# A change to a kernel

A Trainium2 kernel in Tile for eight cores. Each change is traced through the code before it is run; then its result is given, and at the end why.

## The inputs

From the reference program:

~~~python
D_MODEL = 2048
BATCH = 1
SEQ = 256
DEPTH = 2
N_A_LAYERS = DEPTH // 2
N_B_LAYERS = DEPTH - N_A_LAYERS
EPS = 1e-6
GLA_HEADS = 4
GLA_KEY_DIM = D_MODEL // 2
GLA_VAL_DIM = D_MODEL
GLA_HEAD_K = GLA_KEY_DIM // GLA_HEADS
GLA_HEAD_V = GLA_VAL_DIM // GLA_HEADS
GLA_GATE_RANK = 16
GLA_GATE_NORMALIZER = 16.0
GLA_CHUNK = 64
MOBA_HEADS = 16
MOBA_HEAD_DIM = D_MODEL // MOBA_HEADS
MOBA_BLOCK = 256
MOBA_TOPK = 3
MOBA_Q_CHUNK = 32
REL_BUCKETS = 32
REL_MAX_DISTANCE = 128
FFN_HIDDEN = ((8 * D_MODEL // 3 + 255) // 256) * 256
CONV_WIDTH = 3
kernel_name = "yoco_gla_moba_convffn_t5bias"
_drawn_inputs = setup_float32
def setup_float32(seed: int = 0) -> dict:
    key = jax.random.key(0)
    ks = jax.random.split(key, 21)
    f32 = jnp.float32
    def nrm(k, shape, scale):
        return jax.random.normal(k, shape, f32) * scale
    def gain(k, shape):
        return 1.0 + 0.02 * jax.random.normal(k, shape, f32)
    D, KD, VD, R = D_MODEL, GLA_KEY_DIM, GLA_VAL_DIM, GLA_GATE_RANK
    HD = MOBA_HEADS * MOBA_HEAD_DIM
    F = FFN_HIDDEN
    return {
        "x": nrm(ks[0], (BATCH, SEQ, D), 1.0),
        "gla_norm": gain(ks[1], (N_A_LAYERS, D)),
        "gla_w_in": nrm(ks[2], (N_A_LAYERS, D, 2 * KD + 2 * VD), D ** -0.5),
        "gla_gk_w1": nrm(ks[3], (N_A_LAYERS, D, R), D ** -0.5),
        "gla_gk_w2": nrm(ks[4], (N_A_LAYERS, R, KD), R ** -0.5),
        "gla_gk_b": nrm(ks[5], (N_A_LAYERS, KD), 0.1),
        "gla_o_norm": gain(ks[6], (N_A_LAYERS, GLA_HEAD_V)),
        "gla_w_out": nrm(ks[7], (N_A_LAYERS, VD, D), VD ** -0.5),
        "kv_norm": gain(ks[8], (D,)),
        "kv_w": nrm(ks[9], (D, 2 * HD), D ** -0.5),
        "k_norm_w": gain(ks[10], (MOBA_HEAD_DIM,)),
        "moba_norm": gain(ks[11], (N_B_LAYERS, D)),
        "moba_w_q": nrm(ks[12], (N_B_LAYERS, D, HD), D ** -0.5),
        "moba_q_norm": gain(ks[13], (N_B_LAYERS, MOBA_HEAD_DIM)),
        "moba_w_out": nrm(ks[14], (N_B_LAYERS, HD, D), HD ** -0.5),
        "rel_bias": nrm(ks[15], (REL_BUCKETS, MOBA_HEADS), 0.2),
        "ffn_norm": gain(ks[16], (DEPTH, D)),
        "ffn_w_up": nrm(ks[17], (DEPTH, D, 2 * F), D ** -0.5),
        "ffn_conv_w": nrm(ks[18], (DEPTH, CONV_WIDTH, 2 * F), CONV_WIDTH ** -0.5),
        "ffn_conv_b": nrm(ks[19], (DEPTH, 2 * F), 0.02),
        "ffn_w_down": nrm(ks[20], (DEPTH, F, D), F ** -0.5),
    }
def setup_float32(seed=0):
    import zlib
    import numpy as np
    out = dict(_drawn_inputs(seed))
    spreads = {}
    factors = {'gla_o_norm': 4.389,
     'kv_norm': 8.0,
     'k_norm_w': 8.0,
     'moba_norm': 8.0,
     'moba_q_norm': 8.0,
     'ffn_norm': 3.051,
     'ffn_conv_b': 3.02,
     'rel_bias': 3.101}
    for name, (base, spread) in spreads.items():
        noise = np.random.default_rng([zlib.crc32(name.encode()), seed]).standard_normal(out[name].shape)
        drawn = base * np.exp(spread * noise) if base else spread * noise
        out[name] = __import__('jax').numpy.asarray(drawn.astype(out[name].dtype))
    for name, factor in factors.items():
        out[name] = (out[name] * factor).astype(out[name].dtype)
    return out
def setup_inputs():
    return {k: jnp.asarray(v).astype(jnp.bfloat16) for k, v in setup_float32(0).items()}
~~~

## The kernel

This version passes the check below. Parts that the changes do not touch are left out, as marked.

~~~python
import math
import ml_dtypes
import numpy as np
import concourse.bass as bass
from concourse import mybir
ACT = mybir.ActivationFunctionType
ALU = mybir.AluOpType
AX = mybir.AxisListType
BF = mybir.dt.bfloat16
F32 = mybir.dt.float32
HF = mybir.dt.float16
G8 = [list(range(8))]
C8 = ("core_a", "core_b", "hbm")
EPS = 1e-6
H = 128
FH = 704
def input_shard_spec():
    return {
        "gla_gk_w2": (None, None, ("core_a", "core_b")),
        "gla_gk_b": (None, ("core_a", "core_b")),
        "gla_o_norm": (None, "hbm"),
        "gla_w_out": (None, None, C8),
# ... lines 23 to 43 left out
def kernel(tc, ins, outs):
    nc = tc.nc
    out = outs[0]
    mm = nc.tensor.matmul
    V, S, P = nc.vector, nc.scalar, nc.gpsimd
    oh_d = nc.inline_tensor(_bucket_table(), name="oh_tab")
# ... lines 50 to 54 left out
    with ExitStack() as st:
        cst = st.enter_context(tc.sbuf_pool(name="cst", bufs=1))
        wp = st.enter_context(tc.sbuf_pool(name="wp", bufs=1))
        wk = st.enter_context(tc.sbuf_pool(name="wk", bufs=2))
        rcv = st.enter_context(tc.sbuf_pool(name="rcv", bufs=1))
        ps = st.enter_context(tc.psum_pool(name="ps", bufs=1))
        drp = st.enter_context(tc.tile_pool(name="drp", bufs=1, space=bass.MemoryType.DRAM))
        st.enter_context(tc.manual_schedule())
        oall = [rcv.tile([128, 8, 2, H], HF, name=f"oall{i}") for i in range(2)]
        hall = [rcv.tile([128, 8, 2, H], HF, name=f"hall{i}") for i in range(2)]
        o5 = [rcv.tile([128, 8, 2, H], HF, name=f"o5{i}") for i in range(2)]
        hid1 = [rcv.tile([128, 8, 3, H], HF, name=f"hid1{i}") for i in range(2)]
        hid2 = [rcv.tile([128, 8, 3, H], HF, name=f"hid2{i}") for i in range(2)]
# ... lines 68 to 70 left out
        ssr = [rcv.tile([128, 8, 1], F32, name=f"ssr{i}") for i in range(8)]
        idf = cst.tile([128, 128], F32, name="idf")
        P.memset(idf[:], 1.0)
        P.affine_select(out=idf[:], in_=idf[:], pattern=[[1, 128]], compare_op=ALU.is_equal, fill=0.0, base=0, channel_multiplier=-1)
        idb = cst.tile([128, 128], BF, name="idb")
        V.tensor_copy(idb[:], idf[:])
        idh = cst.tile([128, 128], HF, name="idh")
        V.tensor_copy(idh[:], idf[:])
        x = ins["x"]
        xb = wp.tile([128, 5, 2048], BF, name="xb", tag="wd")
        xt = [xb[:, i, :] for i in range(2)]
        xw = [xb[:, 2 + i, :].bitcast(HF).rearrange("p (j t) -> p j t", j=16) for i in range(2)]
        w1 = cst.tile([128, 16, 16], BF, name="w1")
        gnorm = cst.tile([128, 16], BF, name="gnorm")
        nc.sync.dma_start(out=xt[0], in_=x[0, 0:H, :])
        nc.scalar.dma_start(out=xt[1], in_=x[0, H:2 * H, :])
        for i in range(2):
            if i == 0:
                nc.scalar.dma_start(out=gnorm[:], in_=ins["gla_norm"][0, :].rearrange("(p j) -> p j", p=128))
                nc.scalar.dma_start(out=w1[:], in_=ins["gla_gk_w1"][0, :, :].rearrange("(p j) r -> p j r", p=128))
        pid = nc.sync.partition_id()
        head = nc.sync.snap(pid // 2)
        w2 = cst.tile([17, 256], BF, name="w2")
        nc.scalar.dma_start(out=w2[0:16, :], in_=ins["gla_gk_w2"][0, :, :])
        nc.scalar.dma_start(out=w2[16:17, :], in_=ins["gla_gk_b"][0:1, :])
        warm = cst.tile([1, 1], F32, name="warm")
        V.memset(warm[:], 0.0)
        S.activation(warm[:], warm[:], ACT.Exp)
        shared = [t[:] for t in (*oall, *hall, *o5, *hid1, *hid2, *ssr)]
        cc = st.enter_context(tc.collective(replica_groups=G8, shared_outs=shared, sems=32))
        sems = list(cc.sems)
        def bcast(dst, src, a2a=False):
            s = sems.pop(0)
            if a2a:
                n = cc.remote_dma_broadcast_einops(dst, src, remote_sem=s, rearrange="R p S f -> S p R f")
            else:
                n = cc.remote_dma_broadcast_einops(dst, src, remote_sem=s, repeat="R p f -> S p R f")
            cc.wait_inc(s, n, acquire=[dst])
        def w8(nm):
            return wp.tile([128, 16, 256], BF, name=nm, tag="w8", bufs=5)
        wi = ins["gla_w_in"]
        def load_in(nm, off):
            t = w8(nm)
            nc.sync.dma_start(out=t[:], in_=wi[0, :, bass.ds(off, 256)].rearrange("(p j) c -> p j c", p=128))
            return t
        wv = wp.tile([128, 16, 272], BF, name="wv", tag="up01")
        for kh in range(2):
            js = slice(kh * 8, kh * 8 + 8)
            nc.sync.dma_start(out=wv[:, js, 0:256], in_=wi[0, :, bass.ds(pid * 256 + 2048, 256)].rearrange("(p j) c -> p j c", p=128)[:, js, :])
        wq = load_in("wq", head * 256)
        wkk = load_in("wkk", head * 256 + 1024)
        wg = load_in("wg", pid * 256 + 4096)
        vec = cst.tile([12, 128], BF, name="vec")
        relb = cst.tile([33, 2], BF, name="relb")
        V.memset(relb[:], 1.0)
        oht = cst.tile([33, 384], BF, name="oht")
        pmask = cst.tile([128, 8], F32, name="pmask")
        nc.sync.dma_start(out=pmask[:], in_=pm_d[bass.ds(pid, 1), :].partition_broadcast(128))
        xs = cst.tile([128, 2, 256], BF, name="xs")
        nc.sync.dma_start(out=xs[:], in_=x[0, :, bass.ds(pid * 256, 256)].rearrange("(i p) c -> p i c", p=128))
        cvw = cst.tile([16, FH], BF, name="cvw")
        for au in range(2):
            cs = bass.ds(pid * FH + au * 8 * FH, FH)
            nc.sync.dma_start(out=cvw[au * 8:au * 8 + 6, :], in_=ins["ffn_conv_w"][:, :, cs].rearrange("l t c -> (l t) c"))
            nc.sync.dma_start(out=cvw[au * 8 + 6:au * 8 + 8, :], in_=ins["ffn_conv_b"][:, cs])
        def gate(d, g):
            if g is not None:
                tc.add_manual_dep(d.ins, g.ins.name, mybir.DependencyInfo(mybir.DependencyClass.Sync, mybir.DependencyReason.DATA), reason="pace")
        def load_w8(nm, src, g=None):
            t = w8(nm)
            d = nc.sync.dma_start(out=t[:], in_=src.rearrange("(k p) c -> p k c", p=128))
            gate(d, g)
            return t
        CW = (384, 320)
        def up_tiles(L):
            return {(au, ci): wp.tile([128, 16, 384 if (au, ci) != (1, 1) else 320], BF, name=f"up{L}{au}{ci}", tag=f"up{au}{ci}")
                    for ci in range(2) for au in range(2)}
        def up_piece(L, up, n, g=None):
            ci, au, kh = n // 4, (n // 2) % 2, n % 2
            w = CW[ci]
            src = ins["ffn_w_up"][L, kh * 1024:(kh + 1) * 1024, bass.ds(pid * FH + (au * 8 * FH + ci * 384), w)]
            d = nc.sync.dma_start(out=up[au, ci][:, kh * 8:(kh + 1) * 8, 0:w], in_=src.rearrange("(k p) c -> p k c", p=128))
            gate(d, g)
        def load_down(L, g=None):
            if L == 0:
                t = wp.tile([128, 5, 2048], BF, name="wd0", tag="wd")
                th = th0
                wsrc = ins["ffn_w_down"]
                for j in range(5):
                    d = nc.sync.dma_start(out=t[:, j, :], in_=wsrc[0, bass.ds(pid * FH + j * 128, 128), :])
                    gate(d, g)
                nc.sync.dma_start(out=th[64:128, :], in_=wsrc[0, bass.ds(pid * FH + 640, 64), :])
                return t, th
            t = wp.tile([128, 8, 5, 256], BF, name=f"wd{L}", tag="wd")
            th = wp.tile([128, 8, 256], BF, name=f"wdh{L}", tag="wdh")
            cs = bass.ds(pid * 256, 256)
            for c in range(8):
                d = nc.sync.dma_start(out=t[:, c, :, :], in_=ins["ffn_w_down"][L, c * FH:c * FH + 640, cs].rearrange("(j p) n -> p j n", p=128))
                gate(d, g)
            d = nc.sync.dma_start(out=th[64:128, :, :], in_=ins["ffn_w_down"][L, :, cs].rearrange("(c r) n -> r c n", r=FH)[640:704, :, :])
            return t, th
        onf = cst.tile([128, 128], F32, name="onf")
        V.memset(onf[:], 1.0)
        onb = cst.tile([128, 128], BF, name="onb")
        V.memset(onb[:], 1.0)
        nhalf = cst.tile([128, 1], F32, name="nhalf")
        V.memset(nhalf[:], -0.5)
        th0 = wp.tile([128, 2048], BF, name="wdh0", tag="wdh")
        V.memset(th0[0:64, :], 0.0)
        smask = cst.tile([128, 4, 64], F32, name="smask")
# ... lines 181 to 183 left out
        for i in range(2):
            t = cst.tile([17, 128], HF, name=f"tsb{i}")
            V.memset(t[:], 1.0)
            tsb.append(t)
        def mmt(shape, dt=F32, nm="mm"):
            return ps.tile(shape, dt, name=nm, tag="mm", bufs=5)
        def smt(shape, dt=F32, nm="sm"):
            return ps.tile(shape, dt, name=nm, tag="sm", bufs=3)
        def bc2(ap, n):
            return ap.unsqueeze(1).to_broadcast([128, n, ap.shape[-1]])
        def bcast_col(col, nm):
            dg = wk.tile([128, 128], F32, name="dg", tag="dg")
            V.tensor_scalar(dg[:], idf[:], col, None, ALU.mult)
            p = smt([128, 128], nm="bcp")
            mm(p[:], onf[:], dg[:], start=True, stop=True)
            return p
# ... lines 200 to 203 left out
        cw = cst.tile([128, 6, 16], F32, name="cw")
        h = cst.tile([128, 2, 256], F32, name="h")
        rtok = []
        for i in range(2):
            ss = wk.tile([128, 1], F32, name="xss")
            S.activation(xb[:, 4, :], xt[i], ACT.Square, accum_out=ss[:])
            for b in range(2):
                pt = ps.tile([128, 8, 128], BF, name="ptr", tag="mm", bufs=5)
                xv = xt[i].rearrange("t (p j) -> t p j", j=16)
                for j in range(8):
                    nc.tensor.transpose(pt[:, j, :], xv[:, :, b * 8 + j], idb[:])
                V.tensor_tensor(xw[i][:, b * 8:(b + 1) * 8, :], pt[:], gnorm[:, b * 8:(b + 1) * 8].unsqueeze(2).to_broadcast([128, 8, 128]), ALU.mult)
            ms = wk.tile([128, 1], F32, name="xms")
            P.tensor_scalar(ms[:], ss[:], 1.0 / 2048, EPS, ALU.mult, ALU.add)
            rs = cst.tile([128, 1], F32, name=f"xrs{i}")
            P.tensor_tensor(rs[:], ms[:], nhalf[:], ALU.pow)
            rtok.append(rs)
        for r0, r1, ap in ((0, 2, ins["gla_o_norm"][0, :]), (6, 8, ins["ffn_norm"][0, :]), (2, 4, ins["kv_norm"][:]),
                           (4, 6, ins["moba_norm"][0, :]), (8, 10, ins["ffn_norm"][1, :]), (10, 11, ins["k_norm_w"][:]),
                           (11, 12, ins["moba_q_norm"][0, :])):
            P.dma_start(out=vec[r0:r1, :], in_=ap.rearrange("(m p) -> m p", p=128))
        P.dma_start(out=relb[0:32, :], in_=ins["rel_bias"][:, :])
        P.dma_start(out=oht[:], in_=oh_d[:, :])
        vt = []
        tkt = []
        for i in range(2):
            p = mmt([128, 272], nm="pv")
            for j in range(16):
                mm(p[:], xw[i][:, j, :], wv[:, j, :], start=(j == 0), stop=(j == 15))
            v = cst.tile([128, 256], HF, name=f"vt{i}", tag=f"gv{i}")
            S.activation(v[:], p[:, 0:256], ACT.Copy, scale=rtok[i][:])
            vt.append(v)
            t = wk.tile([128, 16], HF, name="tkt")
            V.tensor_scalar(t[:], p[:, 256:272], rtok[i][:], None, ALU.mult)
            tkt.append(t)
        def t_tok(i):
            pt = smt([16, 128], HF, nm="tps")
            nc.tensor.transpose(pt[:], tkt[i][:], idh[:])
            V.tensor_copy(tsb[i][0:16, :], pt[:])
        t_tok(0)
        def proj_T(w, i, nm, mid=None):
            p = mmt([128, 2, 128], nm=nm)
            for m in range(2):
                for j in range(16):
                    mm(p[:, m, :], w[:, j, m * 128:(m + 1) * 128], xw[i][:, j, :], start=(j == 0), stop=(j == 15))
                if mid is not None and m == 0:
                    mid()
            return p
        gke = []
        pgs = []
        def gk_start(i):
            pg = smt([128, 2, 128], nm="gkp")
            for m in range(2):
                mm(pg[:, m, :], w2[:, m * 128:(m + 1) * 128], tsb[i][:], start=True, stop=True)
            e = wk.tile([128, 256], F32, name="gke", tag="s0")
            pgf = pg[:].rearrange("p m t -> p (m t)")
            S.activation(e[:], pgf, ACT.Abs)
            S.activation(e[:], e[:], ACT.Exp, scale=-1.0)
            gke.append(e)
            pgs.append(pgf)
        def gk_mid():
            t_tok(1)
            gk_start(0)
        pqs = [proj_T(wq, 0, "pq", gk_mid)]
        gk_start(1)
        rbc = []
        for i in range(2):
            bp = bcast_col(rtok[i][:], "rb")
            rb = cst.tile([128, 128], F32, name=f"rbc{i}", tag=f"gr{i}")
            V.tensor_copy(rb[:], bp[:])
            rbc.append(rb)
        pqs.append(proj_T(wq, 1, "pq"))
        for i in range(2):
            S.activation(gke[i][:], gke[i][:], ACT.Ln, bias=1.0)
        fq, fi, fe, dch = [], [], [], []
        for i in range(2):
            ls = wk.tile([128, 256], F32, name="gkls", tag="s1")
            V.scalar_tensor_tensor(ls[:], pgs[i], 0.0, gke[i][:], ALU.min, ALU.subtract)
            b = wk.tile([128, 4, 64], F32, name="gkb", tag="s2")
            V.tensor_tensor_scan(b[:].rearrange("p c t -> p (c t)"), smask[:].rearrange("p c t -> p (c t)"), ls[:], 0.0, ALU.mult, ALU.add)
            d = wk.tile([128, 4, 64], F32, name="gkd", tag="s3")
            V.tensor_tensor(d[:], b[:, :, 63:64].to_broadcast([128, 4, 64]), b[:], ALU.subtract)
            eb = wk.tile([128, 2, 128], F32, name=f"eb{i}", tag="s5")
            S.activation(eb[:].rearrange("p m (c t) -> p (m c) t", c=2), b[:], ACT.Exp, scale=1.0 / 16)
            en = wk.tile([128, 2, 128], F32, name=f"en{i}", tag="s6")
            S.activation(en[:].rearrange("p m (c t) -> p (m c) t", c=2), b[:], ACT.Exp, scale=-1.0 / 16)
            ee = wk.tile([128, 2, 128], F32, name=f"ee{i}", tag="s7")
            S.activation(ee[:].rearrange("p m (c t) -> p (m c) t", c=2), d[:], ACT.Exp, scale=1.0 / 16)
            dc = cst.tile([128, 2, 2], F32, name=f"dc{i}")
            V.tensor_copy(dc[:], eb[:].rearrange("p m (c t) -> p m c t", c=2)[:, :, :, 63])
            rb2 = bc2(rbc[i][:], 2)
            V.scalar_tensor_tensor(eb[:], eb[:], 1.0 / 16, rb2, ALU.mult, ALU.mult)
            P.tensor_tensor(en[:], en[:], rb2, ALU.mult)
            P.tensor_tensor(ee[:], ee[:], rb2, ALU.mult)
            fq.append(eb)
            fi.append(en)
            fe.append(ee)
            dch.append(dc)
        qd, KA, KB = [], [], []
        KE = cst.tile([128, 2, 128], F32, name="KE", tag="g0")
        QX = cst.tile([128, 2, 128], F32, name="QX", tag="g1")
        for i in range(2):
            pq = pqs[i]
            q = cst.tile([128, 2, 128], F32, name=f"qd{i}")
            V.tensor_tensor(q[:], pq[:], fq[i][:], ALU.mult)
            qd.append(q)
            if i == 1:
                P.tensor_copy(QX[:, :, 0:64], q[:, :, 0:64])
                P.tensor_tensor(QX[:, :, 64:128], q[:, :, 64:128], dch[1][:, :, 0:1].to_broadcast([128, 2, 64]), ALU.mult)
        for i in range(2):
            pk = proj_T(wkk, i, "pk")
            ka = cst.tile([128, 2, 128], F32, name=f"KA{i}", tag=f"ga{i}")
            kb = cst.tile([128, 2, 128], F32, name=f"KB{i}")
            V.memset(ka[:, :, 64:128], 0.0)
            V.tensor_tensor(ka[:, :, 0:64], pk[:, :, 0:64], fi[i][:, :, 0:64], ALU.mult)
            V.tensor_tensor(kb[:, :, 64:128], pk[:, :, 64:128], fi[i][:, :, 64:128], ALU.mult)
            V.tensor_tensor(kb[:, :, 0:64], pk[:, :, 0:64], fe[i][:, :, 0:64], ALU.mult)
            if i == 0:
                V.tensor_tensor(KE[:, :, 64:128], pk[:, :, 64:128], fe[i][:, :, 64:128], ALU.mult)
                P.tensor_tensor(KE[:, :, 0:64], kb[:, :, 0:64], dch[0][:, :, 1:2].to_broadcast([128, 2, 64]), ALU.mult)
            KA.append(ka)
            KB.append(kb)
        vecs = cst.tile([128, 12], F32, name="vecs")
        qnw = cst.tile([128, 1], F32, name="qnw")
        onw = cst.tile([128, 2], F32, name="onw")
        def small_vecs():
            pvv = smt([128, 12], BF, nm="pvec")
            nc.tensor.transpose(pvv[:], vec[:], idb[0:12, 0:12])
            V.tensor_copy(vecs[:], pvv[:])
            V.tensor_scalar(qnw[:], vecs[:, 11:12], 128.0 ** -0.5, None, ALU.mult)
            V.tensor_scalar(onw[:], vecs[:, 0:2], 0.5, None, ALU.mult)
            for i in range(2):
                pxs = smt([128, 2, 128], BF, nm="pxs")
                for m in range(2):
                    nc.tensor.transpose(pxs[:, m, :], xs[:, i, m * 128:(m + 1) * 128], idb[:])
                V.tensor_copy(h[:, :, i * H:(i + 1) * H], pxs[:])
        bias = cst.tile([128, 2, 256], BF, name="bias")
        skew = cst.tile([128, 2, 384], BF, name="skew", tag="ga0")
        def build_bias():
            rbl = cst.tile([33, 2, 128], BF, name="rbl")
            V.tensor_copy(rbl[:], relb[:].unsqueeze(2).to_broadcast([33, 2, 128]))
            for hd in range(2):
                pb = smt([128, 384], nm="pb")
                mm(pb[:], rbl[:, hd, :], oht[:], start=True, stop=True)
                V.tensor_copy(skew[:, hd, :], pb[:])
        def load_bias():
            scr = drp.tile([2, 128 * 384], BF, name="scr")
            nc.sync.dma_start(out=scr[:, :].rearrange("h (q j) -> q h j", j=384), in_=skew[:])
            nc.sync.dma_start(out=bias[:], in_=scr[:, 127:127 + 128 * 383].rearrange("h (q j) -> q h j", j=383)[:, :, 0:256])
        def conv_params():
            pcw = smt([128, 6, 16], BF, nm="pcw")
            for j in range(5):
                nc.tensor.transpose(pcw[:, j, :], cvw[:, j * 128:(j + 1) * 128], idb[0:16, 0:16])
            pcw2 = smt([128, 2, 16], BF, nm="pcw2")
            nc.tensor.transpose(pcw2[:, 0, :], cvw[:, 576:704], idb[0:16, 0:16])
            nc.tensor.transpose(pcw2[0:64, 1, :], cvw[:, 640:704], idb[0:16, 0:16])
            V.tensor_copy(cw[:, 0:5, 0:8], pcw[:, 0:5, 0:8])
            V.tensor_scalar(cw[:, 0:5, 8:16], pcw[:, 0:5, 8:16], 0.5, None, ALU.mult)
            V.tensor_copy(cw[0:64, 5, 0:8], pcw2[0:64, 1, 0:8])
            V.tensor_scalar(cw[64:128, 5, 0:8], pcw2[64:128, 0, 8:16], 0.5, None, ALU.mult)
        def gla_scores(i, mid=None):
            p = mmt([128, 2, 128], nm="pS")
            for j in range(2):
                mm(p[:, 0, 0:64], KA[i][:, j, :], qd[i][:, j, 0:64], start=(j == 0), stop=(j == 1))
            for j in range(2):
                mm(p[:, 0, 64:128], KB[i][:, j, :], qd[i][:, j, 64:128], start=(j == 0), stop=(j == 1))
            a = cst.tile([128, 128], HF, name=f"att{i}")
            S.copy(a[:], p[:, 0, :])
            P.affine_select(out=a[:], in_=a[:], pattern=[[1, 128]], compare_op=ALU.is_ge, fill=0.0, base=0, channel_multiplier=-1)
            ax = None
            if mid is not None:
                mid()
            if i == 1:
                for j in range(2):
                    mm(p[:, 1, :], KE[:, j, :], QX[:, j, :], start=(j == 0), stop=(j == 1))
                ax = cst.tile([128, 128], HF, name="attx")
                S.copy(ax[:], p[:, 1, :])
            return a, ax
        def gla_out(i, a, ax):
            p = mmt([128, 2, 128], nm="pO")
            for m in range(2):
                if i == 1:
                    mm(p[:, m, :], vt[0][:, m * 128:(m + 1) * 128], ax[:], start=True, stop=False)
                mm(p[:, m, :], vt[i][:, m * 128:(m + 1) * 128], a[:], start=(i == 0), stop=True)
            sq = wk.tile([128, 2, 128], BF, name="osq", tag="s3")
            S.activation(sq[:], p[:], ACT.Square)
            return p, sq
        def col_sum(sq, nm):
            p = smt([128, 1], nm="cs")
            for m in range(2):
                mm(p[:], sq[:, m, :], onb[:, 0:1], start=(m == 0), stop=(m == 1))
            r = wk.tile([128, 1], F32, name="csr")
            d = V.tensor_copy(r[:], p[:])
            return r, d
        ssi = [0]
        def send_ss(rd):
            r, _ = rd
            t = ssr[ssi[0]]
            ssi[0] += 1
            bcast(t[:], r[:])
            return t
        def proj_g(pgt, i, m):
            for j in range(16):
                mm(pgt[:, m, :], wg[:, j, m * 128:(m + 1) * 128], xw[i][:, j, :], start=(j == 0), stop=(j == 15))
        def gla_gate(pgt, p, i):
            g = wk.tile([128, 2, 128], F32, name="gg", tag="s0")
            V.tensor_tensor(g[:], pgt[:], bc2(rbc[i][:], 2), ALU.mult)
            e = wk.tile([128, 2, 128], F32, name="ge", tag="s1")
            S.activation(e[:], g[:], ACT.Tanh, scale=0.5)
            V.scalar_tensor_tensor(e[:], e[:], 1.0, g[:], ALU.add, ALU.mult)
            o = wk.tile([128, 2, 128], F32, name="og", tag="s4")
            for m in range(2):
                V.scalar_tensor_tensor(o[:, m, :], e[:, m, :], onw[:, m:m + 1], p[:, m, :], ALU.mult, ALU.mult)
            return o
        def gla_rstd(sr):
            tmp = wk.tile([128, 8], F32, name="ptmp")
            V.tensor_tensor(tmp[:], sr[:].rearrange("p r o -> p (r o)"), pmask[:], ALU.mult)
            s1 = wk.tile([128, 1], F32, name="ps1")
            V.reduce_sum(s1[:], tmp[:], AX.X)
            V.tensor_scalar(s1[:], s1[:], 1.0 / 512, EPS, ALU.mult, ALU.add)
            P.tensor_tensor(s1[:], s1[:], nhalf[:], ALU.pow)
            return s1
        def gla_send(s1, o, i):
            bp = bcast_col(s1[:], "ob")
            pl = wk.tile([128, 2, 128], HF, name="opl", tag="s7")
            d = V.tensor_tensor(pl[:], o[:], bc2(bp[:], 2), ALU.mult)
            bcast(oall[i][:].rearrange("p c m t -> p c (m t)"), pl[:].rearrange("p m t -> p (m t)"))
            return d
        pgA = mmt([128, 2, 128], nm="pgt")
        proj_g(pgA, 0, 0)
        small_vecs()
        conv_params()
        aA, _ = gla_scores(0)
        proj_g(pgA, 0, 1)
        pA, sqA = gla_out(0, aA, None)
        oA = gla_gate(pgA, pA, 0)
        cA = []
        def mid_a():
            cA.append(col_sum(sqA, "o"))
            cA.append(send_ss(cA[0]))
        aB, axB = gla_scores(1, mid_a)
        rA, srA = cA
        pgB = mmt([128, 2, 128], nm="pgt")
        proj_g(pgB, 1, 0)
        pB, sqB = gla_out(1, aB, axB)
        s1A = gla_rstd(srA)
        dA = gla_send(s1A, oA, 0)
        proj_g(pgB, 1, 1)
        rB = col_sum(sqB, "o")
        srB = send_ss(rB)
        oB = gla_gate(pgB, pB, 1)
        s1B = gla_rstd(srB)
        dB = gla_send(s1B, oB, 1)
        wo = load_w8("wo", ins["gla_w_out"][0, :, :])
        up0 = up_tiles(0)
        for n in range(4):
            up_piece(0, up0, n)
        up_piece(0, up0, 4, rA[1])
        up_piece(0, up0, 5, rB[1])
        up_piece(0, up0, 6, dB)
        def resid_send(p, i, sends):
            sl = slice(i * H, (i + 1) * H)
            V.tensor_tensor(h[:, :, sl], p, h[:, :, sl], ALU.add)
            first = None
            for n, (dst, vi) in enumerate(sends):
                pl = wk.tile([128, 2, 128], HF, name="hpl", tag="s6" if n == 0 else "s5")
                S.activation(pl[:, 0, :], h[:, 0, sl], ACT.Copy, scale=vecs[:, vi:vi + 1])
                d = V.tensor_scalar(pl[:, 1, :], h[:, 1, sl], vecs[:, vi + 1:vi + 2], None, ALU.mult)
                first = first or d
                bcast(dst[:].rearrange("p c m t -> p c (m t)"), pl[:].rearrange("p m t -> p (m t)"))
            sq = wk.tile([128, 2, 128], BF, name="hsq", tag="s7")
            S.activation(sq[:], h[:, :, sl], ACT.Square)
            return sq, d
        def out_proj(w, src, i, nm, mid=None):
            p = mmt([128, 2, 128], nm=nm)
            for m in range(2):
                for k in range(16):
                    mm(p[:, m, :], w[:, k, m * 128:(m + 1) * 128], src[i][:, k // 2, k % 2, :], start=(k == 0), stop=(k == 15))
                if mid is not None and m == 0:
                    mid()
            return p
        def tok_stat(ssx):
            s1 = wk.tile([128, 1], F32, name="ts1", bufs=4)
            V.reduce_sum(s1[:], ssx[:].rearrange("p r o -> p (r o)"), AX.X)
            V.tensor_scalar(s1[:], s1[:], 1.0 / 2048, EPS, ALU.mult, ALU.add)
            return s1
        def tok_rstd(ms):
            rs = wk.tile([128, 1], F32, name="trs", bufs=4)
            P.tensor_tensor(rs[:], ms[:], nhalf[:], ALU.pow)
            return rs
# ... lines 494 to 497 left out
        def ss_a():
            ssx[0] = send_ss(col_sum(sqa, "h"))
        pb_ = out_proj(wo, oall, 1, "pwo", ss_a)
        sqb, gB = resid_send(pb_[:], 1, [(hall[1], 6)])
        hbuf = cst.tile([128, 11, 2 + 256], HF, name="hbuf")
        V.memset(hbuf[:, :, 0:2], 0.0)
        class Up:
            def __init__(self, L, i, up, send):
                self.L, self.i, self.up, self.send = L, i, up, send
                self.rb = wk.tile([128, 128], F32, name="frb", tag="frb")
                self.pay = [wk.tile([128, 3, 128], HF, name=f"hp{k}", tag=f"s{4 + k}") for k in range(2)]
                self.lo = 2 + i * H
                self.pend = None
                self.last = None
                self.ps = {}
            def stats(self):
                rs = tok_rstd(tok_stat(ssx[self.i]))
                bp = bcast_col(rs[:], "fb")
                S.copy(self.rb[:], bp[:])
            def wcol(self, j, au, t):
                L = self.L
                if j == 5:
                    au = 0
                c = au * 8 + (L * 3 + t if t < 3 else 6 + L)
                return cw[:, j, c:c + 1]
            def mm(self, j, hook=None):
                i, up = self.i, self.up
                p = mmt([128, 2, 128], nm="pup")
                ci, o = j // 3, (j % 3) * 128
                na = 2 if j < 5 else 1
                for au in range(na):
                    w = 128
                    for k in range(16):
                        mm(p[:, au, :], up[au, ci][:, k, o:o + w], hall[i][:, k // 2, k % 2, :], start=(k == 0), stop=(k == 15))
                    if hook is not None and au == 0:
                        hook()
                self.ps[j] = p
            def ew(self, j):
# ... lines 536 to 538 left out
                acc = wk.tile([128, 2, 128], F32, name="acc", tag=f"s{j % 2}")
# ... lines 540 to 543 left out
                if na == 2:
                    u0 = wk.tile([128, 128], F32, name="u0", tag="s7")
# ... lines 546 to 553 left out
                si = wk.tile([128, 2, 128], F32, name="si", tag="s2")
# ... lines 555 to 578 left out
        def ss_b():
            csb.append(col_sum(sqb, "h"))
            ssx[1] = send_ss(csb[-1])
            if len(csb) == 1:
                up_piece(0, up0, 7, csb[0][1])
                load_bias()
        def run_up(seq):
            prev = None
            for u, j, hook in seq:
                u.mm(j, hook)
                if prev is not None:
                    prev[0].ew(prev[1])
                prev = (u, j)
            prev[0].ew(prev[1])
        def uh_copy():
            V.tensor_copy(up0[0, 1][:, :, 320:384], up0[1, 1][:, :, 256:320])
        def stats_a():
            uA.stats()
            lw["wd"] = load_down(0)
            lw["kvk"] = load_w8("wkvk", ins["kv_w"][:, bass.ds(pid * 256, 256)])
            lw["kvv"] = load_w8("wkvv", ins["kv_w"][:, bass.ds(pid * 256 + 2048, 256)])
            lw["qq"] = load_w8("wqq", ins["moba_w_q"][0, :, :])
            lw["mo"] = load_w8("wmo", ins["moba_w_out"][0, :, :])
# ... lines 602 to 626 left out
        def sum8(i):
            p = mmt([128, 2, 128], nm="ps8")
            for r in range(8):
                mm(p[:].rearrange("p m t -> p (m t)"), idh[:], dnr[i][:, r, :], start=(r == 0), stop=(r == 7))
            return p
# ... lines 632 to 635 left out
        def hookD():
            p = sum8(0)
            st2[0] = resid_send(p[:], 0, [(hall[0], 2), (oall[0], 4)])
        kB = down0(uB, 1, hookD)
        ssx[0] = send_ss(col_sum(st2[0][0], "h"))
        kn = cst.tile([128, 2, 256], HF, name="kn", tag="g0")
# ... lines 642 to 645 left out
        def pr(p, o, w, src, i):
            for k in range(16):
                mm(p[:], src[i][:, k // 2, k % 2, :], w[:, k, :], start=(k == 0), stop=(k == 15))
        def stat(i):
            ms = tok_stat(ssx[i])
            rsx[i] = tok_rstd(ms)
            etx[i] = wk.tile([128, 1], F32, name="et")
            V.tensor_scalar(etx[i][:], ms[:], EPS, None, ALU.mult)
        def pvm(i):
            pv = mmt([128, 256], nm="pmv")
            pr(pv, 0, wkvv, hall, i)
            v = cst.tile([128, 256], HF, name=f"vm{i}", tag=f"gv{i}")
            S.activation(v[:], pv[:], ACT.Copy, scale=rsx[i][:])
            vm[i] = v
        def squares(p, o):
            ss = wk.tile([128, 2], F32, name=f"qss{o}")
            sq = wk.tile([128, 128], BF, name="qsq", tag="s0")
            for a in range(2):
                S.activation(sq[:], p[:, a * 128:(a + 1) * 128], ACT.Square, accum_out=ss[:, a:a + 1])
            return ss
        def norm(i, p, o, ss):
            V.tensor_scalar(ss[:], ss[:], 1.0 / 128, etx[i][:], ALU.mult, ALU.add)
            P.tensor_tensor(ss[:], ss[:], nhalf[:].to_broadcast([128, 2]), ALU.pow)
            y = wk.tile([128, 2, 128], HF, name="qy", tag="s5" if o else "s6")
            V.tensor_tensor(y[:], p[:].rearrange("p (a f) -> p a f", a=2), ss[:].unsqueeze(2).to_broadcast([128, 2, 128]), ALU.mult)
            return y
        def norm_T(i, y, isk):
            pt = smt([128, 2, 128], HF, nm="qkT")
            for a in range(2):
                nc.tensor.transpose(pt[:, a, :], y[:, a, :], idh[:])
            if isk:
                V.tensor_scalar(kn[:, :, i * H:(i + 1) * H], pt[:], vecs[:, 10:11], None, ALU.mult)
            else:
                qn[i] = cst.tile([128, 2, 128], HF, name=f"qn{i}", tag=f"gr{i}")
                V.tensor_scalar(qn[i][:], pt[:], qnw[:], None, ALU.mult)
        def scores(i):
            ns = 128 * (i + 1)
            p = mmt([128, 2, ns], nm="psc")
            nm = wk.tile([128, 2], F32, name="nmx")
            pe = wk.tile([128, 2, 256], BF, name="pe", tag="s2")
            sm = wk.tile([128, 2], F32, name="psum")
            for hd in range(2):
                mm(p[:, hd, :], qn[i][:, hd, :], kn[:, hd, 0:ns], start=True, stop=False)
                mm(p[:, hd, :], idb[:], bias[:, hd, 256 - ns:256], start=False, stop=True)
                V.tensor_reduce(nm[:, hd:hd + 1], p[:, hd, :], AX.X, ALU.max, negate=True)
                S.activation(pe[:, hd, 0:ns], p[:, hd, :], ACT.Exp, bias=nm[:, hd:hd + 1], accum_out=sm[:, hd:hd + 1])
            return pe, sm
        def soft_T(i, pesm):
            pe, sm = pesm
            ns = 128 * (i + 1)
            ptt = smt([128, 2, 2, 128], BF, nm="ptt")
            pts = wk.tile([128, 2, 2, 128], BF, name="pts", tag="s3")
            for hd in range(2):
                V.reciprocal(sm[:, hd:hd + 1], sm[:, hd:hd + 1])
                V.tensor_scalar(pe[:, hd, 0:ns], pe[:, hd, 0:ns], sm[:, hd:hd + 1], None, ALU.mult)
                for s in range(i + 1):
                    nc.tensor.transpose(ptt[:, hd, s, :], pe[:, hd, s * 128:(s + 1) * 128], idb[:])
                S.copy(pts[:, hd, 0:i + 1, :], ptt[:, hd, 0:i + 1, :])
            return pts
        def attn_out(i, pts):
            po = mmt([128, 2, 128], nm="pmo")
            for hd in range(2):
                for s in range(i + 1):
                    mm(po[:, hd, :], vm[s][:, hd * 128:(hd + 1) * 128], pts[:, hd, s, :], start=(s == 0), stop=(s == i))
            pl = wk.tile([128, 2, 128], HF, name="mopl", tag="s4")
            d = V.tensor_copy(pl[:], po[:])
            bcast(o5[i][:].rearrange("p c m t -> p c (m t)"), pl[:].rearrange("p m t -> p (m t)"))
            return d
        pkA = mmt([128, 256], nm="pk")
        pr(pkA, 256, wkvk, hall, 0)
        ksA = squares(pkA, 256)
# ... lines 717 to 719 left out
        kyA = norm(0, pkA, 256, ksA)
        pqA = mmt([128, 256], nm="pq")
        pr(pqA, 0, wqq, oall, 0)
        qsA = squares(pqA, 0)
        cs1 = col_sum(st2[1][0], "h")
        ssx[1] = send_ss(cs1)
        up_piece(1, up1, 4, cs1[1])
        up_piece(1, up1, 5, cs1[1])
# ... lines 728 to 758 left out
        def h3_tok():
            for i in range(2):
                pt = smt([128, 256], nm="h3p")
                for m in range(2):
                    nc.tensor.transpose(pt[:, m * 128:(m + 1) * 128], h[:, m, i * H:(i + 1) * H], idf[:])
                S.copy(h3t[:, i, :], pt[:])
        def uh_copy1():
            V.tensor_copy(up1[0, 1][:, :, 320:384], up1[1, 1][:, :, 256:320])
# ... lines 767 to 769 left out
        for i in range(2):
            fo = o5[i][:].bitcast(BF).rearrange("p c m t -> p (c m t)")
            for q in range(2):
# ... lines 773 to 784 left out
                ob = wk.tile([128, w], BF, name="ob", tag="s4")
# ... lines 786 to 790 left out
~~~

## The check

Each version is built for the chip and then run in the instruction-level simulator with its race detector on. The run must end, and the outputs must be finite and agree with the reference within bounds. A version can fail by a data race, a semaphore race, a deadlock, NaN or inf, wrong values, a read of memory that it has not written, or a refusal by the build. The simulator fills memory that was never written with NaN and refuses most reads of bytes that still belong to an earlier tile. Tile gives a tile its slot at its first write; tiles of one tag take their slots in the order in which the code first writes them, while other ready work may be reordered; a deadlock over slots is found when the kernel is built. The race detector takes semaphore waits and drains, with what follows from them, as order. Queue order serves between TensorE's matmuls and transposes, except in the row-tile case below; on another engine it does not order a compute instruction's write after an earlier compute instruction's read, whatever the distance. It also counts as data races, when nothing orders them, two engines on one PSUM bank and 32-partition quadrant, reads included; two matmuls from different row tiles of one tiling mode into one bank and quadrant; and two Pool instructions in which different Q7 cores both read or both write the same 16 partitions, the cores being counted from each operand's start partition. A wait on an engine's compute instruction covers its earlier compute instructions. Most reads of SBUF or PSUM bytes last written under another tensor's name are refused, padding included.

## Change 1, to the kernel above

~~~diff
--- before.py
+++ after.py
@@ -79,6 +79,7 @@
         x = ins["x"]
         xb = wp.tile([128, 5, 2048], BF, name="xb", tag="wd")
         xt = [xb[:, i, :] for i in range(2)]
+        xwa = xb[:, 2:4, :].bitcast(HF).rearrange("p i (j t) -> p i j t", j=16)
         xw = [xb[:, 2 + i, :].bitcast(HF).rearrange("p (j t) -> p j t", j=16) for i in range(2)]
         w1 = cst.tile([128, 16, 16], BF, name="w1")
         gnorm = cst.tile([128, 16], BF, name="gnorm")
@@ -93,9 +94,7 @@
         w2 = cst.tile([17, 256], BF, name="w2")
         nc.scalar.dma_start(out=w2[0:16, :], in_=ins["gla_gk_w2"][0, :, :])
         nc.scalar.dma_start(out=w2[16:17, :], in_=ins["gla_gk_b"][0:1, :])
-        warm = cst.tile([1, 1], F32, name="warm")
-        V.memset(warm[:], 0.0)
-        S.activation(warm[:], warm[:], ACT.Exp)
+        S.preload_act_table_set("natural_log_exp_and_others")
         shared = [t[:] for t in (*oall, *hall, *o5, *hid1, *hid2, *ssr)]
         cc = st.enter_context(tc.collective(replica_groups=G8, shared_outs=shared, sems=32))
         sems = list(cc.sems)
@@ -240,17 +239,19 @@
             pt = smt([16, 128], HF, nm="tps")
             nc.tensor.transpose(pt[:], tkt[i][:], idh[:])
             V.tensor_copy(tsb[i][0:16, :], pt[:])
+        pbc = smt([128, 2, 128], nm="rb")
+        for i in range(2):
+            dg = wk.tile([128, 128], F32, name="dg", tag="dg")
+            V.tensor_scalar(dg[:], idf[:], rtok[i][:], None, ALU.mult)
+            mm(pbc[:, i, :], onf[:], dg[:], start=True, stop=True)
+        rbc = cst.tile([128, 2, 128], F32, name="rbc")
         t_tok(0)
-        def proj_T(w, i, nm, mid=None):
-            p = mmt([128, 2, 128], nm=nm)
-            for m in range(2):
-                for j in range(16):
-                    mm(p[:, m, :], w[:, j, m * 128:(m + 1) * 128], xw[i][:, j, :], start=(j == 0), stop=(j == 15))
-                if mid is not None and m == 0:
-                    mid()
-            return p
-        gke = []
-        pgs = []
+        t_tok(1)
+        V.tensor_copy(rbc[:], pbc[:])
+        def proj_T(p, w, m, j0=0, j1=16):
+            for j in range(j0, j1):
+                mm(p[:, m, :, :], w[:, j, m * 128:(m + 1) * 128], xwa[:, :, j, :], start=(j == 0), stop=(j == 15))
+        pgs, gke = [], []
         def gk_start(i):
             pg = smt([128, 2, 128], nm="gkp")
             for m in range(2):
@@ -259,23 +260,22 @@
             pgf = pg[:].rearrange("p m t -> p (m t)")
             S.activation(e[:], pgf, ACT.Abs)
             S.activation(e[:], e[:], ACT.Exp, scale=-1.0)
+            S.activation(e[:], e[:], ACT.Ln, bias=1.0)
             gke.append(e)
             pgs.append(pgf)
-        def gk_mid():
-            t_tok(1)
-            gk_start(0)
-        pqs = [proj_T(wq, 0, "pq", gk_mid)]
+        pq = mmt([128, 2, 2, 128], nm="pq")
+        proj_T(pq, wq, 0, 0, 4)
+        gk_start(0)
+        proj_T(pq, wq, 0, 4, 8)
         gk_start(1)
-        rbc = []
-        for i in range(2):
-            bp = bcast_col(rtok[i][:], "rb")
-            rb = cst.tile([128, 128], F32, name=f"rbc{i}", tag=f"gr{i}")
-            V.tensor_copy(rb[:], bp[:])
-            rbc.append(rb)
-        pqs.append(proj_T(wq, 1, "pq"))
-        for i in range(2):
-            S.activation(gke[i][:], gke[i][:], ACT.Ln, bias=1.0)
-        fq, fi, fe, dch = [], [], [], []
+        proj_T(pq, wq, 0, 8, 16)
+        proj_T(pq, wq, 1)
+        pk = mmt([128, 2, 2, 128], nm="pk")
+        proj_T(pk, wkk, 0)
+        proj_T(pk, wkk, 1)
+        fq = cst.tile([128, 2, 2, 128], F32, name="fq")
+        fi, fe, dch = [], [], []
+        bs = []
         for i in range(2):
             ls = wk.tile([128, 256], F32, name="gkls", tag="s1")
             V.scalar_tensor_tensor(ls[:], pgs[i], 0.0, gke[i][:], ALU.min, ALU.subtract)
@@ -283,6 +283,9 @@
             V.tensor_tensor_scan(b[:].rearrange("p c t -> p (c t)"), smask[:].rearrange("p c t -> p (c t)"), ls[:], 0.0, ALU.mult, ALU.add)
             d = wk.tile([128, 4, 64], F32, name="gkd", tag="s3")
             V.tensor_tensor(d[:], b[:, :, 63:64].to_broadcast([128, 4, 64]), b[:], ALU.subtract)
+            bs.append((b, d))
+        for i in range(2):
+            b, d = bs[i]
             eb = wk.tile([128, 2, 128], F32, name=f"eb{i}", tag="s5")
             S.activation(eb[:].rearrange("p m (c t) -> p (m c) t", c=2), b[:], ACT.Exp, scale=1.0 / 16)
             en = wk.tile([128, 2, 128], F32, name=f"en{i}", tag="s6")
@@ -290,36 +293,33 @@
             ee = wk.tile([128, 2, 128], F32, name=f"ee{i}", tag="s7")
             S.activation(ee[:].rearrange("p m (c t) -> p (m c) t", c=2), d[:], ACT.Exp, scale=1.0 / 16)
             dc = cst.tile([128, 2, 2], F32, name=f"dc{i}")
+            rb2 = bc2(rbc[:, i, :], 2)
+            V.scalar_tensor_tensor(fq[:, :, i, :], eb[:], 1.0 / 16, rb2, ALU.mult, ALU.mult)
             V.tensor_copy(dc[:], eb[:].rearrange("p m (c t) -> p m c t", c=2)[:, :, :, 63])
-            rb2 = bc2(rbc[i][:], 2)
-            V.scalar_tensor_tensor(eb[:], eb[:], 1.0 / 16, rb2, ALU.mult, ALU.mult)
             P.tensor_tensor(en[:], en[:], rb2, ALU.mult)
             P.tensor_tensor(ee[:], ee[:], rb2, ALU.mult)
-            fq.append(eb)
             fi.append(en)
             fe.append(ee)
             dch.append(dc)
+        S.preload_act_table(ACT.Tanh)
         qd, KA, KB = [], [], []
         KE = cst.tile([128, 2, 128], F32, name="KE", tag="g0")
         QX = cst.tile([128, 2, 128], F32, name="QX", tag="g1")
-        for i in range(2):
-            pq = pqs[i]
-            q = cst.tile([128, 2, 128], F32, name=f"qd{i}")
-            V.tensor_tensor(q[:], pq[:], fq[i][:], ALU.mult)
-            qd.append(q)
-            if i == 1:
-                P.tensor_copy(QX[:, :, 0:64], q[:, :, 0:64])
-                P.tensor_tensor(QX[:, :, 64:128], q[:, :, 64:128], dch[1][:, :, 0:1].to_broadcast([128, 2, 64]), ALU.mult)
-        for i in range(2):
-            pk = proj_T(wkk, i, "pk")
+        qda = cst.tile([128, 2, 2, 128], F32, name="qd")
+        V.tensor_tensor(qda[:], pq[:], fq[:], ALU.mult)
+        qd = [qda[:, :, i, :] for i in range(2)]
+        P.tensor_copy(QX[:, :, 0:64], qd[1][:, :, 0:64])
+        P.tensor_tensor(QX[:, :, 64:128], qd[1][:, :, 64:128], dch[1][:, :, 0:1].to_broadcast([128, 2, 64]), ALU.mult)
+        for i in range(2):
+            pki = pk[:, :, i, :]
             ka = cst.tile([128, 2, 128], F32, name=f"KA{i}", tag=f"ga{i}")
             kb = cst.tile([128, 2, 128], F32, name=f"KB{i}")
             V.memset(ka[:, :, 64:128], 0.0)
-            V.tensor_tensor(ka[:, :, 0:64], pk[:, :, 0:64], fi[i][:, :, 0:64], ALU.mult)
-            V.tensor_tensor(kb[:, :, 64:128], pk[:, :, 64:128], fi[i][:, :, 64:128], ALU.mult)
-            V.tensor_tensor(kb[:, :, 0:64], pk[:, :, 0:64], fe[i][:, :, 0:64], ALU.mult)
+            V.tensor_tensor(ka[:, :, 0:64], pki[:, :, 0:64], fi[i][:, :, 0:64], ALU.mult)
+            V.tensor_tensor(kb[:, :, 64:128], pki[:, :, 64:128], fi[i][:, :, 64:128], ALU.mult)
+            V.tensor_tensor(kb[:, :, 0:64], pki[:, :, 0:64], fe[i][:, :, 0:64], ALU.mult)
             if i == 0:
-                V.tensor_tensor(KE[:, :, 64:128], pk[:, :, 64:128], fe[i][:, :, 64:128], ALU.mult)
+                V.tensor_tensor(KE[:, :, 64:128], pki[:, :, 64:128], fe[i][:, :, 64:128], ALU.mult)
                 P.tensor_tensor(KE[:, :, 0:64], kb[:, :, 0:64], dch[0][:, :, 1:2].to_broadcast([128, 2, 64]), ALU.mult)
             KA.append(ka)
             KB.append(kb)
@@ -402,12 +402,9 @@
             ssi[0] += 1
             bcast(t[:], r[:])
             return t
-        def proj_g(pgt, i, m):
-            for j in range(16):
-                mm(pgt[:, m, :], wg[:, j, m * 128:(m + 1) * 128], xw[i][:, j, :], start=(j == 0), stop=(j == 15))
-        def gla_gate(pgt, p, i):
+        def gla_gate(p, i):
             g = wk.tile([128, 2, 128], F32, name="gg", tag="s0")
-            V.tensor_tensor(g[:], pgt[:], bc2(rbc[i][:], 2), ALU.mult)
+            V.tensor_tensor(g[:], pgt[:, :, i, :], bc2(rbc[:, i, :], 2), ALU.mult)
             e = wk.tile([128, 2, 128], F32, name="ge", tag="s1")
             S.activation(e[:], g[:], ACT.Tanh, scale=0.5)
             V.scalar_tensor_tensor(e[:], e[:], 1.0, g[:], ALU.add, ALU.mult)
@@ -429,38 +426,31 @@
             d = V.tensor_tensor(pl[:], o[:], bc2(bp[:], 2), ALU.mult)
             bcast(oall[i][:].rearrange("p c m t -> p c (m t)"), pl[:].rearrange("p m t -> p (m t)"))
             return d
-        pgA = mmt([128, 2, 128], nm="pgt")
-        proj_g(pgA, 0, 0)
+        pgt = mmt([128, 2, 2, 128], nm="pgt")
+        proj_T(pgt, wg, 0)
         small_vecs()
         conv_params()
         aA, _ = gla_scores(0)
-        proj_g(pgA, 0, 1)
+        aB, axB = gla_scores(1)
+        proj_T(pgt, wg, 1, 0, 8)
         pA, sqA = gla_out(0, aA, None)
-        oA = gla_gate(pgA, pA, 0)
-        cA = []
-        def mid_a():
-            cA.append(col_sum(sqA, "o"))
-            cA.append(send_ss(cA[0]))
-        aB, axB = gla_scores(1, mid_a)
-        rA, srA = cA
-        pgB = mmt([128, 2, 128], nm="pgt")
-        proj_g(pgB, 1, 0)
+        proj_T(pgt, wg, 1, 8, 12)
+        rA = col_sum(sqA, "o")
+        srA = send_ss(rA)
         pB, sqB = gla_out(1, aB, axB)
+        proj_T(pgt, wg, 1, 12, 16)
+        rB = col_sum(sqB, "o")
+        srB = send_ss(rB)
+        oA = gla_gate(pA, 0)
         s1A = gla_rstd(srA)
         dA = gla_send(s1A, oA, 0)
-        proj_g(pgB, 1, 1)
-        rB = col_sum(sqB, "o")
-        srB = send_ss(rB)
-        oB = gla_gate(pgB, pB, 1)
+        oB = gla_gate(pB, 1)
         s1B = gla_rstd(srB)
         dB = gla_send(s1B, oB, 1)
         wo = load_w8("wo", ins["gla_w_out"][0, :, :])
         up0 = up_tiles(0)
-        for n in range(4):
-            up_piece(0, up0, n)
-        up_piece(0, up0, 4, rA[1])
-        up_piece(0, up0, 5, rB[1])
-        up_piece(0, up0, 6, dB)
+        for n, g in enumerate((None, None, rB[1], dA, dB, dB, dB)):
+            up_piece(0, up0, n, g)
         def resid_send(p, i, sends):
             sl = slice(i * H, (i + 1) * H)
             V.tensor_tensor(h[:, :, sl], p, h[:, :, sl], ALU.add)
~~~

### Trace

**1. Inventory, in diff order.**
- `xwa`: a view of `xb[:, 2:4, :]`, [128,2,16,128] HF.
- `warm`, its memset and its Exp go. `S.preload_act_table_set(...)` comes.
- `pbc` (tag sm) and two `dg` tiles replace the `bcast_col` calls. `rbc` becomes one cst tile [128,2,128] F32, without tags gr0/gr1.
- `t_tok(1)` moves up. `proj_T` now streams both token halves, N=256, into a given tile.
- Ln moves into `gk_start`. `pq` and `pk` become [128,2,2,128] F32 in tag mm.
- `fq` becomes a cst tile [128,2,2,128] F32. `eb` is no longer overwritten. A Tanh preload is added.
- `qda` replaces `qd0`/`qd1`. K products read `pk[:, :, i, :]`.
- `proj_g` goes and `pgt` is one tile. Scores, sums and sends are reordered.
- Pieces 0..6 of `up0` get gates None, None, `rB[1]`, dA, dB, dB, dB.

**2. `xwa`.** Each row holds 2048 two-byte values = 16×128. `xwa[:, :, j, :]` therefore has an i step of 2048 elements and t contiguous, 256 columns, with dim 0 alone carrying partitions. The bytes are written by `V.tensor_tensor(xw[i][:, b * 8:(b + 1) * 8, :], ...)` in the same tile `xb`, so Tile sees the dependency. The view's order (i, t) matches `p[:, m, :, :]`.

**3. Accumulation in one bank.** `pq` is 2·2·128·4 = 2048 B, exactly one bank. Does the start of m=1 clear an unfinished m=0 group? The Trainium skill (PSUM) states that `first_mm` clears the bits, not the data, of the whole bank. For `pq`, m=0 runs j 0–3, 4–7 and 8–15, with `stop` at 15, before m=1 issues j=0. The intervening `gk_start` matmuls write other banks. `pk` runs m=0 wholly, then m=1. For `pgt`, m=1 runs 0–7, 8–11 and 12–15 after m=0 has finished. Cleared bits hit only completed sums. `pbc` holds two single-matmul groups, likewise sound.

**4. sm slots (3).** First writes among the printed tiles: `pbc`, tps0, tps1, gkp0, gkp1. gkp0 and gkp1 need slots released by earlier tiles: the tps0 and tps1 copies and `V.tensor_copy(rbc[:], pbc[:])` all stand before `gk_start(0)`, and the last needs only the two `pbc` matmuls. `pvec` takes the third slot. The next transposes need gkp0 and gkp1, whose last reader is the `ls` operation, written earlier. No cycle.

**5. mm slots (5).** Four `ptr` take 0–3, pv0 4, pv1 0, `pq` 1, `pk` 2, `pgt` 3, pS0 4, pS1 0, pO0 1, pO1 2. pO0 needs `pq` read by `V.tensor_tensor(qda[:], pq[:], fq[:], ...)`; pO1 needs the K products. Both precede. The five live tiles pgt, pS0, pS1, pO0, pO1 fit.

**6. Gate factors.** `fq[:, :, i, :]` for i=0 and 1 fills every (m,i,t) before `qda` reads it. `dc` reads the undamaged exponential in `eb`, as required. `qd[i]` is now an AP, and `qd[i][:, j, 0:64]` indexes [128,2,128] correctly. Pool's `en`, `ee` and `QX` operands are SBUF and start at partition 0. PSUM operands appear only on VectorE, one per instruction.

**7. wk tags, two bufs.** s2 holds b0,b1 and s3 holds d0,d1, both pairs live across the new loop split; the next s3 user is `osq`, after all Exp reads. s0 passes from `gke` to `gg`; s7 from `ee` to `opl`, after the K products. `csr` holds rA and rB. All fit.

**8. Tables.** Does removing `warm` leave a reader? None is printed. Square, Abs, Exp and Ln use the engine normally; the ScalarE page says a compiler pass places needed loads. The Trainium skill does not say anything of the preload builder calls.

**9. Sends and gates.** Order is now ssA, ssB, oall0, oall1, identical on every core, with one semaphore per `sems.pop(0)`. ssA and ssB depend only on local sums. dB depends on srB and earlier work, and not on the `up0` loads it gates. No cycle.

**10. SBUF, in bytes per partition, 32-byte padding.**
- wp: wd 20480, w8 5·8192 = 40960, up 3·12288+10240 = 47104, wdh 4096. Sum 112640.
- rcv printed: oall, hall, o5 3·8192, hid1 and hid2 2·12288, ssr 256. Sum 49408.
- wk: s0–s7 8192, dg 512, frb 512, eleven small tags 352; times 2 = 19136; ts1 and trs at four bufs 256. Sum 19392.
- cst before, first part: tables, weights and masks from `idf` to `smask` 7456 (warm's 32 included), tsb 512, cw 384, h 2048, xrs 64. Running 10464.
- cst before, second part: gv 1024, gr 1024, dc 64, KE and QX 2048, qd 2048, ga0 1536, ga1 1024, KB 2048, vecs/qnw/onw 128, bias 1024, rbl 512, att and attx 768, hbuf 5696. Sum 29408.

Before: 210848. The SBUF page gives about 208 KiB usable after the descriptor scratch, 212992 B; `P.dma_start` uses the SWDGE rings. 2144 B remain before the left-out allocations, among them any for `h3t` and `dnr`, which may be aliased.

**11. Growth.** Does `rbc` merely replace gr0/gr1? No: `qn[i]` still uses `tag=f"gr{i}"`, 512 B each, so those slots stay and `rbc` adds 1024. `fq` is new at 2·2·128·4 = 2048, while `eb` keeps s5 for `hpl` too. `qda` equals the two old `qd` tiles. Removing `warm` gives back 32. Net +3040: 213888, over 212992 by 896 from printed tiles alone. Counting the small tiles unpadded saves about 928 and would bring it barely under, but the 32-byte padding is the stated rule, and unseen tiles can only add.

**12. Weighing.** Dataflow, bank groups, slots and send order close. The riskiest of those, the shared `pq` bank, is closed by m=0 completing before `proj_T(pq, wq, 1)`. What stays open is space: the untagged `fq` and `rbc` push the pools just past the usable size. The margin is thin and "about 208 KiB" is approximate, but allocation happens at the build, before anything in the simulator could fail. The forecast is a refusal for lack of SBUF, with a pass the close alternative.

Verdict before the run: the build refuses it (chance of passing: 48 in 100).

### Result

The version was refused by the build.

~~~text
ValueError: Not enough space for pool "rcv" with 48.25 kb per partition, max_allocated=0 in MemoryType.SB. There was 47.21875 kb per partition left
Pool allocated at kernel.py:70
~~~

## Trying a fix

Steps 10 and 11 found it: `rcv` needs 48.25 kb, the counted 49408 bytes, and 47.21875 remain, 1056 bytes short. The repair must recover that much. `fq` is dead before `hbuf` is first written, so one shared slot recovers 2048; merging `rbc` with `gr0` would recover only 512.

~~~diff
--- before.py
+++ after.py
@@ -274,5 +274,5 @@
         proj_T(pk, wkk, 0)
         proj_T(pk, wkk, 1)
-        fq = cst.tile([128, 2, 2, 128], F32, name="fq")
+        fq = cst.tile([128, 2, 2, 128], F32, name="fq", tag="hb")
         fi, fe, dch = [], [], []
         bs = []
@@ -490,5 +490,5 @@
         pb_ = out_proj(wo, oall, 1, "pwo", ss_a)
         sqb, gB = resid_send(pb_[:], 1, [(hall[1], 6)])
-        hbuf = cst.tile([128, 11, 2 + 256], HF, name="hbuf")
+        hbuf = cst.tile([128, 11, 2 + 256], HF, name="hbuf", tag="hb")
         V.memset(hbuf[:, :, 0:2], 0.0)
         class Up:
~~~

The shared slot keeps the 5696 bytes of `hbuf`, so `cst` shrinks by 2048 and `rcv` fits with 992 bytes over. The last reader of `fq` is the `qda` product, ahead of the `hbuf` memset on the same engine, so no slot cycle arises. A left-out read of an unwritten part of `hbuf` would be refused, but so it would have been before, as a read of memory that it has not written. The remaining risk is a fault of the change that the refusal hid, in its reordered operations or preload calls. Chance of passing: 84 in 100.

The patched version passed the check.

The pass confirms that the shared slot makes room, and that the reordered operations and preload calls satisfy the check; the patched version was not run on a chip. The patch cures the fault for the check. The memset of `hbuf` now has to wait for the last read of `fq`. The 992 bytes to spare are a recount that the pass does not print. Putting `rbc` in the slot of `gr0` would add 512 bytes, untested.

## Why change 1 failed

The rule is the allocator's capacity check, which the message states: every SBUF pool must fit per partition beside the others. Before the change, `eb` was overwritten in place and the per-half `rbc` tiles lay in the slots that `qn` takes later. The same reckoning gives the earlier kernel 1984 B to spare, less than the growth of 3040 B.

On a chip. The build refuses this version, so no program exists and nothing reaches a chip.

The trace in hindsight. Step 11 decided it: `rbc` does not replace the `gr0` and `gr1` slots, `fq` is wholly new, and the growth recounts. Step 10's pool sums recount too. Step 11's excess of 896 B is 160 B below the real shortage; likely the capacity figure of 212992 holds that difference, since, as step 12 says, "about 208 KiB" is approximate. The message shows neither how small tiles are padded nor the whole capacity. Step 6's "PSUM operands appear only on VectorE" holds for the factor and product lines that it treats; in `gk_start`, ScalarE also reads PSUM, in `S.activation(e[:], pgf, ACT.Abs)`. The dataflow, bank and slot steps first met a run in the patched version, and its pass agrees with them.

To carry over. When a change merges per-half tiles into one untagged tile in a nearly full SBUF, check whether each old tag still has another user, since its slot then stays, and add the growth to the pool totals in padded bytes.
